# A change to a kernel

A Trainium2 kernel in Tile for eight cores. Each change is traced through the code before it is run; then its result is given, and at the end why.

## The inputs

From the reference program:

~~~python
D_MODEL = 1024
BATCH = 1
SEQ = 2048
DEPTH = 1
CHUNK = 64
HEAD_DIM = 64
CONV_GROUPS = 8
CONV_DIM = CONV_GROUPS * HEAD_DIM
RWKV_HEADS = 8
RWKV_DIM = RWKV_HEADS * HEAD_DIM
MIX_DIM = CONV_DIM + RWKV_DIM
CONV_K = 3
DECAY_RANK = 64
ICLR_RANK = 64
GATE_RANK = 160
D_FF = 2816
RWKV_COLS = 3 * RWKV_DIM + DECAY_RANK + ICLR_RANK + GATE_RANK
IN_COLS = 3 * CONV_DIM + RWKV_COLS
RMS_EPS = 1e-6
GN_EPS = HEAD_DIM * 1e-5
kernel_name = 'hybrid_shortconv_rwkv7_convffn_block'
_drawn_inputs = setup_float32
def setup_float32(seed: int = 0) -> dict:
    key = jax.random.key(0)
    ks = iter(jax.random.split(key, 32))
    nrm = lambda shape, s: jax.random.normal(next(ks), shape, jnp.float32) * s
    L = DEPTH
    return {
        'x': jax.random.normal(next(ks), (BATCH, SEQ, D_MODEL), jnp.float32),
        'pre_mix_g': 1.0 + nrm((L, D_MODEL), 0.02),
        'w_in': nrm((L, D_MODEL, IN_COLS), D_MODEL ** -0.5),
        'conv_a_w': nrm((L, CONV_K, CONV_DIM), 0.5),
        'shift_mu': jax.random.uniform(next(ks), (L, RWKV_COLS), jnp.float32),
        'w0': jax.random.uniform(next(ks), (L, RWKV_DIM), jnp.float32, -6.0, 0.0),
        'w2': nrm((L, DECAY_RANK, RWKV_DIM), 0.1),
        'a0': nrm((L, RWKV_DIM), 0.1),
        'a2': nrm((L, ICLR_RANK, RWKV_DIM), ICLR_RANK ** -0.5),
        'g2': nrm((L, GATE_RANK, RWKV_DIM), GATE_RANK ** -0.5),
        'k_k': 0.85 + nrm((L, RWKV_DIM), 0.02),
        'k_a': 1.0 + nrm((L, RWKV_DIM), 0.02),
        'r_k': nrm((L, RWKV_HEADS, HEAD_DIM), 0.1),
        'lnx_w': 1.0 + nrm((L, RWKV_DIM), 0.02),
        'lnx_b': nrm((L, RWKV_DIM), 0.01),
        'w_out': nrm((L, MIX_DIM, D_MODEL), MIX_DIM ** -0.5),
        'post_mix_g': 1.0 + nrm((L, D_MODEL), 0.02),
        'pre_ffn_g': 1.0 + nrm((L, D_MODEL), 0.02),
        'w_up': nrm((L, D_MODEL, 2 * D_FF), D_MODEL ** -0.5),
        'ffn_conv_w': nrm((L, CONV_K, 2 * D_FF), 0.5),
        'ffn_conv_b': nrm((L, 2 * D_FF), 0.01),
        'w_down': nrm((L, D_FF, D_MODEL), D_FF ** -0.5),
        'post_ffn_g': 1.0 + nrm((L, D_MODEL), 0.02),
    }
def setup_float32(seed=0):
    import zlib
    import numpy as np
    out = dict(_drawn_inputs(seed))
    spreads = {}
    factors = {'w2': 3.252,
     'a0': 3.448,
     'k_k': 15.791,
     'k_a': 5.65,
     'lnx_w': 6.178,
     'lnx_b': 29.639,
     'post_mix_g': 3.467,
     'pre_ffn_g': 3.44,
     'ffn_conv_b': 5.976,
     'post_ffn_g': 17.191}
    for name, (base, spread) in spreads.items():
        noise = np.random.default_rng([zlib.crc32(name.encode()), seed]).standard_normal(out[name].shape)
        drawn = base * np.exp(spread * noise) if base else spread * noise
        out[name] = __import__('jax').numpy.asarray(drawn.astype(out[name].dtype))
    for name, factor in factors.items():
        out[name] = (out[name] * factor).astype(out[name].dtype)
    return out
def setup_inputs():
    return {k: jnp.asarray(v).astype(jnp.bfloat16) for k, v in setup_float32(0).items()}
~~~

## The kernel

This version passes the check below. Parts that the changes do not touch are left out, as marked.

~~~python
import numpy as np
import ml_dtypes
import concourse.bass as bass
from concourse import mybir
from concourse.replica_groups import get_cc_xor_peer_info
BF = mybir.dt.bfloat16
F32 = mybir.dt.float32
ACT = mybir.ActivationFunctionType
ALU = mybir.AluOpType
NCORE = 8
TOK = 256
NIN = 260
NM = 258
LN2 = 0.6931471805599453
def input_shard_spec():
    return {}
C_ID, C_IST, C_CST, C_BON, C_MA, C_MR, C_MP, C_SC, C_ONE, C_END = (
    0, 128, 192, 256, 384, 448, 512, 576, 832, 960)
def _consts():
    c = np.zeros((128, C_END), np.float32)
    c[:, C_ID:C_ID + 128] = np.eye(128)
    i64 = np.eye(64)
# ... lines 23 to 34 left out
def _pidtab():
    tb = np.zeros((8, 128, 17), np.float32)
    for p in range(8):
        tb[p, :, 0] = float(p > 0)
        tb[p, :, 1 + p] = 1.0
        if p > 0:
            tb[p, :, 9 + p - 1] = 1.0
    return tb.reshape(8 * 128, 17)
def kernel(tc, ins, outs):
    nc = tc.nc
    out = outs[0]
    V, S, G, P = nc.vector, nc.scalar, nc.gpsimd, nc.tensor
    cst_d = nc.inline_tensor(_consts(), name="cst_tab")
    pid_d = nc.inline_tensor(_pidtab(), name="pid_tab")
    def mm(o, l, r, start=True, stop=True):
        return P.matmul(o, l, r, start=start, stop=stop, skip_group_check=True)
    def bc(ap, n):
        return ap.unsqueeze(2).to_broadcast(list(ap.shape) + [n])
# ... lines 53 to 58 left out
    A = mid.enter_context(tc.sbuf_pool(name="A", bufs=1))
# ... lines 60 to 64 left out
    x_tm = [A0.tile([128, 1024], BF, name=f"x_tm{i}") for i in range(2)]
    x_h = A0.tile([4, 1024], BF, name="x_h")
    pm = pers.tile([128, 17], F32, name="pm")
    cst = pers.tile([128, C_END], BF, name="cst")
    par1 = pers.tile([128, 128], BF, name="par1")
    par = pers.tile([128, 128], BF, name="par")
    V.memset(par1[:], 0.0)
    V.memset(par[:], 0.0)
    first = S.preload_act_table_set("natural_log_exp_and_others")
# ... lines 74 to 84 left out
    w2p = pers.tile([128, 512], BF, name="w2p")
    a2p = pers.tile([128, 512], BF, name="a2p")
    g2a = pers.tile([128, 512], BF, name="g2a")
    g2b = pers.tile([32, 512], BF, name="g2b")
    V.memset(w2p[64:128, :], 0.0)
    V.memset(a2p[0:64, :], 0.0)
    def prow(eng, t, base, row, name, src, n):
        eng.dma_start(out=t[row:row + n, :], in_=src.rearrange("(n p) -> n p", p=128))
        off[name] = base + row
# ... lines 94 to 103 left out
    def wload(src, shape, pool=wpool, tag="w", bufs=8):
        t = pool.tile([128, 4096], BF, name="wslot", tag=tag, bufs=bufs)
        n = shape[0] * shape[1]
        v = t[:, 0:n].rearrange("p (a b) -> p a b", b=shape[1])
        nc.sync.dma_start(out=v, in_=src)
        return v
    w_in = ins["w_in"][0].rearrange("(k p) c -> p k c", p=128)
    WL = wload(w_in[:, :, 3072:3360], (8, 288))
# ... lines 112 to 119 left out
    def late(src):
        t = wpool.tile([128, 4096], BF, name="wslot", tag="w", bufs=8)
        v = t[:].rearrange("p (a b) -> p a b", b=512)
        wgate.append((v, src))
        return v
    WgB = late(w_in[:, :, 0:512])
# ... lines 126 to 128 left out
    WO = [late(w_o[:, :, i * 512:(i + 1) * 512]) for i in range(2)]
    ident = cst[:, C_ID:C_ID + 128]
    ist = cst[:, C_IST:C_IST + 64]
    censt = cst[:, C_CST:C_CST + 64]
    bones = cst[:, C_BON:C_BON + 128]
    ones = cst[:, C_ONE:C_ONE + 128]
    pf = pers.tile([128, 80], F32, name="pf")
    pd = pers.tile([128, 64], F32, name="pd")
    fc = pers.tile([128, 176], F32, name="fc")
    xT = pers.tile([128, 8, NM], BF, name="xT")
    yT = pers.tile([128, 8, NM], BF, name="yT")
    every = pers.tile([128, 8, 528], BF, name="every")
    mine = pers.tile([128, 528], BF, name="mine")
    ohI = pers.tile([128, 16, 64], BF, name="ohI")
    def PF(name, i):
        return pf[:, off[name] + i:off[name] + i + 1]
    def pm_tile(name="mmp"):
        return psA.tile([128, 512], F32, name=name, tag="ps", bufs=8)
    def pw_tile(name="wkp"):
        return psA.tile([128, 512], F32, name=name, tag="ps", bufs=8)
    xnT = A.tile([128, 8, NIN], BF, name="xnT")
    rkb = A.tile([128, 4, 128], BF, name="rkb")
    sqs = A0.tile([128, 1024], BF, name="sqs")
    xn = [A0.tile([128, 1024], BF, name=f"xn{i}") for i in range(2)]
    xm = A0.tile([4, 1024], BF, name="xm")
    eps_r = pers.tile([128, 1], F32, name="eps_r")
    V.memset(eps_r[:], 1e-6)
    def AF(*args, **kw):
        with tc.issue_after(first.ins):
            return S.activation(*args, **kw)
    pt = psA.tile([128, 32], BF, name="pt", tag="ps", bufs=8)
    P.transpose(pt[:], par1[0:32, :], ident[0:32, 0:32])
    V.tensor_copy(pf[:, 0:32], pt[:])
    mu0 = off["mu"]
    V.tensor_scalar(xm[:], x_h[:], pm[0:4, 0:1], None, ALU.mult)
    tph = psA.tile([128, 8, 4], BF, name="tph", tag="ps", bufs=8)
    for k in range(8):
        P.transpose(tph[:, k, :], xm[:, k * 128:(k + 1) * 128], ident[0:4, 0:4])
    xhT = A0.tile([128, 8, 4], F32, name="xhT")
    V.tensor_copy(xhT[:], tph[:])
    xhq = A0.tile([128, 8, 4], BF, name="xhq")
    V.tensor_tensor(xhq[:], xhT[:], xhT[:], ALU.mult)
    psh = pw_tile()
    for k in range(8):
        mm(psh[:, 0:4], ones, xhq[:, k, :], k == 0, k == 7)
    rh = A0.tile([128, 8], F32, name="rh")
    with tc.manual_schedule(engines={mybir.EngineType.Activation}):
        for i in range(2):
            s1 = A0.tile([128, 4], F32, name=f"s1_{i}")
            AF(sqs[:], x_tm[i][:], ACT.Square, scale=1.0 / 32, accum_out=s1[:, 0:1])
            AF(s1[:, 1:2], s1[:, 0:1], ACT.Ln, bias=eps_r[:])
            AF(s1[:, 2:3], s1[:, 1:2], ACT.Exp, scale=-0.5)
            V.tensor_scalar(xn[i][:], x_tm[i][:], s1[:, 2:3], None, ALU.mult)
        AF(rh[:, 0:4], psh[:, 0:4], ACT.Ln, scale=1.0 / 1024, bias=eps_r[:])
        rmsx = AF(rh[:, 4:8], rh[:, 0:4], ACT.Exp, scale=-0.5)
        tload = S.preload_act_table_set("sigmoid_and_others")
    V.tensor_copy(xT[:, :, 0:2], xhT[:, :, 2:4])
    V.tensor_tensor(xhT[:], xhT[:], bc(pf[:, 0:8], 4), ALU.mult)
    V.tensor_tensor(xnT[:, :, 0:4], xhT[:], rh[:, 4:8].unsqueeze(1).to_broadcast([128, 8, 4]), ALU.mult)
    V.tensor_scalar(pd[:, 0:15], pf[:, mu0:mu0 + 15], -1.0, 1.0, ALU.mult, ALU.add)
    def xT_part(i):
        for hf in range(2):
            tp = psA.tile([128, 4, 128], BF, name="tp", tag="ps", bufs=8)
            for k in range(4):
                kk_ = hf * 4 + k
                P.transpose(tp[:, k, :], x_tm[i][:, kk_ * 128:(kk_ + 1) * 128], ident)
            V.tensor_copy(xT[:, hf * 4:hf * 4 + 4, 2 + i * 128:130 + i * 128], tp[:])
    def xnT_part(i):
        for hf in range(2):
            tp = psA.tile([128, 4, 128], BF, name="tp", tag="ps", bufs=8)
            for k in range(4):
                kk_ = hf * 4 + k
                P.transpose(tp[:, k, :], xn[i][:, kk_ * 128:(kk_ + 1) * 128], ident)
            V.tensor_tensor(xnT[:, hf * 4:hf * 4 + 4, 4 + i * 128:132 + i * 128], tp[:],
                            bc(pf[:, hf * 4:hf * 4 + 4], 128), ALU.mult)
# ... lines 204 to 210 left out
    def proj(w, c0, n):
        ps = pm_tile()
        for k in range(8):
            last = mm(ps[0:n, 0:NIN], w[:, k, c0:c0 + n], xnT[:, k, :], k == 0, k == 7)
        proj.last = last
        return ps
    def shifted(w, c0, n, mi, dst, dve=False):
        ps = proj(w, c0, n)
        t = A1.tile([128, NM], BF, name="sh", tag="sh", bufs=4)
        if dve:
            V.tensor_scalar(t[0:n, :], ps[0:n, 1:1 + NM], pf[0:n, mu0 + mi:mu0 + mi + 1], None, ALU.mult)
        else:
            S.activation(t[0:n, :], ps[0:n, 1:1 + NM], ACT.Copy, scale=pf[0:n, mu0 + mi:mu0 + mi + 1])
        V.scalar_tensor_tensor(dst, ps[0:n, 2:2 + NM], pd[0:n, mi:mi + 1], t[0:n, :], ALU.mult, ALU.add)
    tanhs = []
    def gate_act(fn, o, i_, **kw):
        with tc.issue_after(tload.ins):
            tanhs.append(S.activation(o, i_, fn, **kw))
    manual = contextlib.ExitStack()
    manual.enter_context(tc.manual_schedule(engines={mybir.EngineType.PE}))
    lo = A1.tile([128, NM], BF, name="lo")
    shifted(WL, 0, 128, 12, lo[:])
    gate_mm = proj.last
    gdq = [A1.tile([128, NM], BF, name="gdq0"), A1.tile([32, NM], BF, name="gdq1")]
# ... lines 235 to 238 left out
    sz = A1.tile([128, 4, TOK], F32, name="sz")
    sa = A1.tile([128, 4, NM], BF, name="sa")
    g = A.tile([128, 4, NM], BF, name="g")
    for i in range(4):
        ps = pw_tile()
        mm(ps[:, 0:NM], w2p[:, i * 128:(i + 1) * 128], lo[:])
        gate_act(ACT.Sigmoid, sz[:, i, :], ps[:, 2:NM], bias=PF("w0", i))
        ps = pw_tile()
        mm(ps[:, 0:NM], a2p[:, i * 128:(i + 1) * 128], lo[:])
        gate_act(ACT.Sigmoid, sa[:, i, :], ps[:, 0:NM], bias=PF("a0", i))
    for i in range(2):
        gate_act(ACT.Sigmoid, gdq[i][:], gdq[i][:])
# ... lines 251 to 254 left out
    def AE(*args, **kw):
        with tc.issue_after(lnexp.ins):
            return S.activation(*args, **kw)
    kkb = A.tile([128, 4, 128], BF, name="kkb")
    def params2():
        pt = psA.tile([128, 48], BF, name="pt", tag="ps", bufs=8)
        P.transpose(pt[:], par[0:48, :], ident[0:48, 0:48])
        V.tensor_copy(pf[:, 32:80], pt[:])
        V.tensor_tensor(pd[:, 32:36], pf[:, off["kk"]:off["kk"] + 4], pf[:, off["kk"]:off["kk"] + 4], ALU.mult)
        V.tensor_scalar(pd[:, 28:32], pf[:, off["ka"]:off["ka"] + 4], -1.0, 1.0, ALU.mult, ALU.add)
        for i in range(4):
            V.tensor_scalar(kkb[:, i, :], bones, pd[:, 32 + i:33 + i], None, ALU.mult)
    def params3():
        for i in range(4):
            V.tensor_scalar(rkb[:, i, :], bones, PF("rk", i), None, ALU.mult)
    r = A.tile([128, 4, NM], BF, name="r")
    k = A1.tile([128, 4, NM], BF, name="k")
    v = A.tile([128, 4, NM], BF, name="v")
    bbg = A.tile([128, 4, NM], BF, name="bbg")
    gE = A.tile([128, 4, 4], F32, name="gE")
    Yl = A.tile([128, 4, NM], BF, name="Yl")
    Rt = A.tile([128, 4, NM], BF, name="Rt")
    bias_rn = A.tile([128, 1], F32, name="brn")
    V.memset(bias_rn[:], 16 * LN2)
    HP = [dict() for _ in range(4)]
    j4 = lambda ap: ap.rearrange("p (j t) -> p j t", t=64)
    HB = [slice(0, 64), slice(64, 128)]
    def mb(c0, n):
        return cst[:, c0:c0 + n].unsqueeze(1).to_broadcast([128, 4, n])
    def t1(name, dt=BF, n=TOK, bufs=2):
        return A1.tile([128, n], dt, name=name, tag=name, bufs=bufs)
    DEC = 0.60653065971263342
    def proj_k(i):
        shifted(Wk, i * 128, 128, 4 + i, k[:, i, :], i < 2)
    def scan(i):
        c = t1("c", F32)
        V.tensor_tensor_scan(c[:], cst[:, C_SC:C_SC + 256], sz[:, i, :], 0.0, ALU.mult, ALU.add)
        c3 = j4(c[:])
        E1 = A1.tile([128, 4, 65], BF, name=f"E1_{i}")
        G.memset(E1[:, :, 0:1], 1.0)
        E3 = t1("E3", bufs=4)
        AE(E3[:], c[:], ACT.Exp, scale=DEC)
        AE(E1[:, :, 1:65], c3, ACT.Exp, scale=-DEC)
        AE(gE[:, i, :], c3[:, :, 63], ACT.Exp, scale=-DEC)
        dI = A1.tile([128, TOK], BF, name=f"dI{i}")
        gEb = bc(gE[:, i, :], 64)
        G.tensor_tensor(j4(dI[:]), ist.unsqueeze(1).to_broadcast([128, 4, 64]), gEb, ALU.mult)
        HP[i].update(E1=E1, E3=E3, dI=dI, gEb=gEb)
    def ksquare(i):
        ksq = t1("ksq")
        G.tensor_tensor(ksq[:], k[:, i, 2:NM], k[:, i, 2:NM], ALU.mult)
        HP[i]["ksq"] = ksq
    def prep_k(i):
        d = HP[i]
        E1, E3, gEb = d["E1"], d["E3"], d["gEb"]
        ps = pw_tile()
        mm(ps[:, 0:TOK], kkb[:, i, :], d["ksq"][:])
        ln = t1("ln", F32)
        V.tensor_scalar(ln[:], ps[:, 0:TOK], 1e-24, None, ALU.max)
        AE(ln[:], ln[:], ACT.Ln, scale=float(2.0 ** 32))
        rn = t1("rn")
        AE(rn[:], ln[:], ACT.Exp, scale=-0.5, bias=bias_rn[:])
        kn = t1("kn")
        V.scalar_tensor_tensor(kn[:], k[:, i, 2:NM], PF("kk", i), rn[:], ALU.mult, ALU.mult)
        AR = A.tile([128, 4, 2, 64], BF, name=f"AR{i}")
        Bf, Kf, Bg, Kg, kna = t1("Bf", bufs=4), t1("Kf", bufs=4), t1("Bg", bufs=4), t1("Kg", bufs=4), t1("kna")
        V.tensor_tensor(AR[:, :, 0, :], j4(kn[:]), E1[:, :, 0:64], ALU.mult)
        V.tensor_tensor(kna[:], kn[:], sa[:, i, 2:NM], ALU.mult)
        V.tensor_tensor(Bf[:], kna[:], E3[:], ALU.mult)
        k4 = t1("k4", n=NM, bufs=4)
        V.tensor_scalar(k4[:], sa[:, i, :], PF("ka", i), pd[:, 28 + i:29 + i], ALU.mult, ALU.add)
        V.tensor_tensor(k4[:], k4[:], k[:, i, :], ALU.mult)
        V.tensor_tensor(Kf[:], k4[:, 2:NM], E3[:], ALU.mult)
        G.tensor_tensor(j4(Bg[:]), j4(Bf[:]), gEb, ALU.mult)
        G.tensor_tensor(j4(Kg[:]), j4(Kf[:]), gEb, ALU.mult)
        d.update(AR=AR, Bf=Bf, Kf=Kf, Bg=Bg, Kg=Kg, k4=k4)
    def prep_r(i):
        d = HP[i]
        shifted(Wr, i * 128, 128, i, r[:, i, :])
        V.tensor_tensor(d["AR"][:, :, 1, :], j4(r[:, i, 2:NM]), d["E1"][:, :, 1:65], ALU.mult)
    def prep_v(i):
        shifted(Wv, i * 128, 128, 8 + i, v[:, i, :])
    def scores(i):
        d = HP[i]
        AR, Bf, Kf = d["AR"], d["Bf"], d["Kf"]
        QTB = A.tile([128, 4, 2, 64], BF, name=f"QTB{i}")
        MM_ = A.tile([128, 4, 2, 64], BF, name=f"MM{i}")
        PP = A1.tile([128, 4, 64], BF, name=f"PP{i}", bufs=2)
        QT = A1.tile([128, 4, 2, 64], BF, name=f"QT{i}", bufs=2)
        sq_, sp_, sm_ = pw_tile(), pw_tile(), pw_tile()
        q3 = sq_[:].rearrange("p (j q c) -> p j q c", j=4, c=64)
        m3 = sm_[:].rearrange("p (j q c) -> p j q c", j=4, c=64)
        s3 = sp_[:, 0:256].rearrange("p (j c) -> p j c", c=64)
        for j in range(4):
            for b in HB:
                t0 = j * 64
                mm(q3[b, j], Bf[b, t0:t0 + 64], AR[b, j])
                mm(s3[b, j], AR[b, j, 0, :], Bf[b, t0:t0 + 64])
        V.tensor_tensor(QTB[:].rearrange("p j q c -> p j (q c)"), sq_[:].rearrange("p (j n) -> p j n", j=4),
                        mb(C_MA, 128), ALU.mult)
        V.tensor_tensor(PP[:], s3, mb(C_MP, 64), ALU.mult)
        V.tensor_tensor(QT[:, :, 1, :], QTB[:, :, 0, :], mb(C_IST, 64), ALU.add)
        for j in range(4):
            for b in HB:
                t0 = j * 64
                mm(m3[b, j], Kf[b, t0:t0 + 64], AR[b, j])
        V.tensor_tensor(MM_[:].rearrange("p j q c -> p j (q c)"), sm_[:].rearrange("p (j n) -> p j n", j=4),
                        mb(C_MA, 128), ALU.mult)
        d.update(QTB=QTB, MM=MM_, PP=PP, QT=QT)
    def tokmaj(i):
        d = HP[i]
        AR, Bg, Kg, k4 = d["AR"], d["Bg"], d["Kg"], d["k4"]
        VB = A.tile([128, 2, 4, 64], BF, name=f"VB{i}")
        RX = A.tile([128, 3, 4, 64], BF, name=f"RX{i}")
        ps1, ps2 = pw_tile(), pw_tile()
        p1 = ps1[:].rearrange("p (q j c) -> p q j c", q=2, c=64)
        p2 = ps2[:].rearrange("p (q j c) -> p q j c", q=2, c=64)
        for j in range(4):
            for b in HB:
                t0 = j * 64
                mm(p1[b, 0, j, :], v[b, i, 2 + t0:66 + t0], censt[b, :])
                mm(p1[b, 1, j, :], Bg[b, t0:t0 + 64], ist[b, :])
        for j in range(4):
            for b in HB:
                t0 = j * 64
                mm(p2[b, 0, j, :], AR[b, j, 0, :], ist[b, :])
                mm(p2[b, 1, j, :], Kg[b, t0:t0 + 64], ist[b, :])
        S.copy(VB[:].rearrange("p q j c -> p (q j c)"), ps1[:])
        S.copy(RX[:, 1:3].rearrange("p q j c -> p (q j c)"), ps2[:])
        d.update(VB=VB, RX=RX)
    def bonus_a(i):
        rk = t1("rkk", n=NM)
        G.tensor_tensor(rk[:], r[:, i, :], HP[i]["k4"][:], ALU.mult)
        HP[i]["rkk"] = rk
    def bonus_b(i):
        ps = pw_tile()
        mm(ps[:, 0:NM], rkb[:, i, :], HP[i]["rkk"][:])
        bb = t1("bb", n=NM)
        V.tensor_tensor(bb[:], ps[:, 0:NM], v[:, i, :], ALU.mult)
        V.tensor_scalar(bb[:], bb[:], PF("lb", i), None, ALU.add)
        G.tensor_tensor(bbg[:, i, :], bb[:], g[:, i, :], ALU.mult)
        G.tensor_scalar(g[:, i, :], g[:, i, :], PF("lw", i), None, ALU.mult)
    def mv(i):
        d = HP[i]
        pv = pw_tile()
        pv3 = pv[:, 0:256].rearrange("p (j c) -> p j c", c=64)
        for j in range(4):
            for b in HB:
                mm(pv3[b, j], d["MM"][b, j, 0, :], d["VB"][b, 0, j, :])
        S.copy(d["RX"][:, 0], pv3)
    def level(i, lev):
        d = HP[i]
        QT, PP = d["QT"], d["PP"]
        l1 = pw_tile()
        l13 = l1[:].rearrange("p (j q c) -> p j q c", j=4, c=64)
        if lev < 5:
            l2 = pw_tile()
            l23 = l2[:, 0:256].rearrange("p (j c) -> p j c", c=64)
        if lev == 0:
            QTB = d["QTB"]
            for j in range(4):
                for b in HB:
                    mm(l13[b, j, 0, :], PP[b, j, :], QTB[b, j, 0, :])
                    mm(l23[b, j], QTB[b, j, 0, :], PP[b, j, :])
            PPn = A1.tile([128, 4, 64], BF, name=f"PP{i}", bufs=2)
            V.tensor_copy(PPn[:], l23)
            S.copy(QT[:, :, 0, :], l13[:, :, 0, :])
            d["PP"] = PPn
            return
        for j in range(4):
            for b in HB:
                if lev < 4:
                    mm(l13[b, j], PP[b, j, :], QT[b, j], True, False)
                else:
                    mm(l13[b, j, 1, :], PP[b, j, :], QT[b, j, 1, :], True, False)
                mm(l13[b, j, 1, :], ist[b, :], QT[b, j, 1, :], False, True)
                if lev < 5:
                    mm(l23[b, j], QT[b, j, 0, :], PP[b, j, :])
        QTn = A1.tile([128, 4, 2, 64], BF, name=f"QT{i}", bufs=2)
        if lev < 4:
            S.copy(QTn[:].rearrange("p j q c -> p (j q c)"), l1[:])
        else:
            (S.copy if i % 2 == 0 else V.tensor_copy)(QTn[:, :, 1, :], l13[:, :, 1, :])
        if lev < 5:
            PPn = A1.tile([128, 4, 64], BF, name=f"PP{i}", bufs=2)
            (V.tensor_copy if lev < 4 or i % 2 == 0 else S.copy)(PPn[:], l23)
            d["PP"] = PPn
        d["QT"] = QTn
    def fin_x(i):
        d = HP[i]
        QT, RX = d["QT"], d["RX"]
        xp = pw_tile()
        xp4 = xp[:].rearrange("p (j q c) -> p j q c", j=4, c=64)
        XW = A.tile([128, 4, 2, 64], BF, name=f"XW{i}")
        for j in range(4):
            for b in HB:
                mm(xp4[b, j], QT[b, j, 1, :], RX[b, 0:2, j, :])
        S.copy(XW[:].rearrange("p j q c -> p (j q c)"), xp[:])
        d["XW"] = XW
    def fin_g(i):
        d = HP[i]
        XW, VB, AR, QTB = d["XW"], d["VB"], d["AR"], d["QTB"]
        gp = pw_tile()
        gp3 = gp[:].rearrange("p (q j c) -> p q j c", q=2, c=64)
        GT = A.tile([128, 4, 64], BF, name=f"GT{i}")
        Re = A.tile([128, 4, 64], BF, name=f"Re{i}")
        for j in range(4):
            for b in HB:
                mm(gp3[b, 0, j], XW[b, j, 1, :], VB[b, 1, j, :])
                mm(gp3[b, 1, j], XW[b, j, 1, :], QTB[b, j, 1, :])
        V.tensor_tensor(GT[:], j4(d["dI"][:]), gp3[:, 0], ALU.subtract)
        V.tensor_tensor(Re[:], AR[:, :, 1, :], gp3[:, 1], ALU.subtract)
        d.update(GT=GT, Re=Re)
    fcr = [pers.tile([88, 128], BF, name=f"fcr{i}") for i in range(2)]
    fcw = ins["ffn_conv_w"][0].rearrange("k (n p) -> (k n) p", p=128)
    nc.sync.dma_start(out=fcr[0][:], in_=fcw[0:88, :])
    nc.sync.dma_start(out=fcr[1][0:44, :], in_=fcw[88:132, :])
    nc.sync.dma_start(out=fcr[1][44:88, :], in_=ins["ffn_conv_b"][0].rearrange("(n p) -> n p", p=128))
    gpb = pers.tile([128, 1024], BF, name="gpb")
    nc.sync.dma_start(out=gpb[:], in_=ins["post_ffn_g"][0:1, :].to_broadcast([128, 1024]))
    for v_, src in wgate:
        dma = nc.sync.dma_start(out=v_, in_=src)
        tc.add_manual_dep(dma.ins, gate_mm.ins.name, mybir.DependencyInfo(
            mybir.DependencyClass.Sync, mybir.DependencyReason.DATA), reason="conv weights behind the first projection")
    def gate(i):
        ps = pw_tile()
        mm(ps[:, 0:NM], g2a[:, i * 128:(i + 1) * 128], sgd[0][:], True, False)
        mm(ps[:, 0:NM], g2b[:, i * 128:(i + 1) * 128], sgd[1][:], False, True)
        S.copy(g[:, i, :], ps[:, 0:NM])
    proj_k(0)
    params2()
    ksquare(0)
    scan(0)
    proj_k(1)
    ksquare(1)
    scan(1)
    proj_k(2)
    prep_k(0)
    ksquare(2)
    scan(2)
    prep_r(0)
    prep_k(1)
    proj_k(3)
    ksquare(3)
    scan(3)
    prep_k(2)
    params3()
    prep_v(0)
    scores(0)
    prep_r(1)
    prep_k(3)
    tokmaj(0)
    scores(1)
    prep_v(1)
    mv(0)
    prep_r(2)
    tokmaj(1)
    scores(2)
    bonus_a(0)
    prep_v(2)
    mv(1)
    gate(0)
    prep_r(3)
    bonus_b(0)
    tokmaj(2)
    scores(3)
    bonus_a(1)
    gate(1)
    prep_v(3)
    mv(2)
    bonus_b(1)
    bonus_a(2)
    gate(2)
    level(0, 0)
    level(1, 0)
    tokmaj(3)
    gate(3)
    bonus_a(3)
    mv(3)
    bonus_b(2)
    bonus_b(3)
    level(2, 0)
    level(3, 0)
    V.tensor_tensor(ohI[:], bc(pm[:, 1:17], 64), ist.unsqueeze(1).to_broadcast([128, 16, 64]), ALU.mult)
    zer = A.tile([128, 512], BF, name="zer")
    V.memset(zer[:], 0.0)
    part = A.tile([128, 8, NM], BF, name="part")
    sqx = part
    for dt in range(8):
        G.tensor_tensor(sqx[:, dt, :], xT[:, dt, :], xT[:, dt, :], ALU.mult)
    cv = {}
    def conv_b(i):
        ps = proj(WgB, i * 128, 128)
        gB = A.tile([128, NIN], BF, name="gB", tag="gB", bufs=2)
        S.copy(gB[:], ps[:, 0:NIN])
        cv["gB"] = gB
    def conv_h(i):
        ps = proj(WhA, i * 128, 128)
        u = A.tile([128, NIN], BF, name="u", tag="u", bufs=2)
        V.tensor_tensor(u[:], ps[:, 0:NIN], cv["gB"][:], ALU.mult)
        t0 = A.tile([128, NM], BF, name="t0", tag="t0", bufs=1)
        t1_ = A.tile([128, NM], BF, name="t1", tag="t1", bufs=1)
        t2 = A.tile([128, NM], BF, name="t2", tag="t2", bufs=1)
        V.tensor_scalar(t0[:], u[:, 0:NM], PF("ca", i), None, ALU.mult)
        V.tensor_scalar(t1_[:], u[:, 1:1 + NM], PF("ca", 4 + i), None, ALU.mult)
        V.tensor_scalar(t2[:], u[:, 2:2 + NM], PF("ca", 8 + i), None, ALU.mult)
        V.tensor_tensor(t1_[:], t1_[:], t2[:], ALU.add)
        V.tensor_tensor(t0[:], t0[:], t1_[:], ALU.add)
        cv["t0"] = t0
    def conv_c(i):
        ps = proj(WgC, i * 128, 128)
        V.tensor_tensor(yT[:, i, :], ps[:, 2:2 + NM], cv["t0"][:], ALU.mult)
    def half_out(dt):
        ps = pm_tile()
        for e in range(4):
            mm(ps[:, 0:NM], WO[dt // 4][:, e, (dt % 4) * 128:(dt % 4 + 1) * 128], yT[:, e, :], e == 0, e == 3)
        S.copy(part[:, dt, :], ps[:, 0:NM])
    fillers = []
    for i in range(4):
        fillers += [(conv_b, i), (conv_h, i), (conv_c, i)]
    fillers += [(half_out, dt) for dt in range(8)]
    def fill(n):
        for _ in range(min(n, len(fillers))):
            f, i = fillers.pop(0)
            f(i)
    for lev in range(1, 6):
        for i in range(4):
            level(i, lev)
    for i in range(4):
        fin_x(i)
    fill(1)
    for i in range(4):
        fin_g(i)
    fill(1)
    mv_ = mine[:, 0:512].rearrange("p (q i c) -> p q i c", q=2, c=64)
    mh = mine[:, 512:528].rearrange("p (q i c) -> p q i c", q=2, c=2)
    Sst = {}
    for j in range(4):
        if j < 3:
            Sst[j] = [A.tile([128, 2, 128], BF, name=f"Sst{q}", bufs=3) for q in range(2)]
        prv = Sst.get(j - 1)
        for q in range(2):
            sp = pw_tile()
            sp3 = sp[:, 0:256].rearrange("p (i n) -> p i n", i=2)
            for e in range(2):
                i = 2 * q + e
                d = HP[i]
                for b in HB:
                    mm(sp3[b, e, 0:64], d["VB"][b, 1, j, :], d["XW"][b, j, 0, :], True, False)
# ... lines 604 to 606 left out
                    if j == 0:
                        mm(sp3[b, e, 64:128], d["GT"][b, j, :], ist[b, :])
                    elif j < 3:
                        mm(sp3[b, e, 64:128], d["GT"][b, j, :], prv[q][b, e, 64:128])
                    else:
                        mm(sp3[b, e, 64:128], prv[q][b, e, 64:128], d["GT"][b, j, :])
            cp = V.tensor_copy if q == 0 else S.copy
            if j < 3:
                cp(Sst[j][q][:], sp3)
            else:
                cp(mv_[:, 0, 2 * q:2 * q + 2], sp3[:, :, 64:128])
                cp(mv_[:, 1, 2 * q:2 * q + 2], sp3[:, :, 0:64])
        if j < 3:
            fill(1)
    def outputs(op3, j, c0):
        for i in range(4):
            d = HP[i]
            for b in HB:
                mm(op3[b, 0, i], d["XW"][b, j, 0, :], d["QTB"][b, j, 1, c0:], True, False)
                mm(op3[b, 0, i], d["VB"][b, 0, j, :], d["MM"][b, j, 1, c0:], False, j == 0)
                if j > 0:
                    mm(op3[b, 0, i], Sst[j - 1][i // 2][b, i % 2, 0:64], d["Re"][b, j, c0:], False, True)
                    mm(op3[b, 1, i], Sst[j - 1][i // 2][b, i % 2, 64:128], d["Re"][b, j, c0:])
    op = pw_tile()
    op3 = op[:, 0:16].rearrange("p (q i t) -> p q i t", q=2, t=2)
    outputs(op3, 3, 62)
# ... lines 633 to 638 left out
    for j in range(4):
        op = pw_tile()
        op3 = op[:].rearrange("p (q i t) -> p q i t", q=2, t=64)
        outputs(op3, j, 0)
        V.tensor_copy(Yl[:, :, 2 + j * 64:66 + j * 64], op3[:, 0])
        if j == 0:
            for i in range(4):
                G.tensor_copy(Rt[:, i, 2:66], HP[i]["Re"][:, 0, :])
        else:
            S.copy(Rt[:, :, 2 + j * 64:66 + j * 64], op3[:, 1])
    S0 = A.tile([128, NM], F32, name="S0")
    ps0 = pm_tile()
    for dt in range(8):
        mm(ps0[:, 0:NM], ones, sqx[:, dt, :], dt == 0, dt == 7)
    S.copy(S0[:], ps0[:, 0:NM])
    fill(len(fillers) - 9)
    for i in range(2):
        pt2 = psA.tile([128, 128], BF, name="pt2", tag="ps", bufs=8)
        P.transpose(pt2[:, 0:88], fcr[i][:], ident[0:88, 0:88])
        V.tensor_copy(fc[:, i * 88:(i + 1) * 88], pt2[:, 0:88])
    e1.close()
    e2 = contextlib.ExitStack()
    A2 = e2.enter_context(tc.sbuf_pool(name="A2", bufs=1, reuse_waits="tile"))
    eps_gn = A2.tile([128, 1], F32, name="eps_gn")
    V.memset(eps_gn[:], 64e-5)
    hal = A2.tile([128, 16], F32, name="hal")
    hb = A2.tile([128, 16], BF, name="hb")
    hm = A2.tile([128, 8, 16], F32, name="hm")
    ev = every[:, :, 0:512].rearrange("p r (q i c) -> p r q i c", q=2, c=64)
    sel = pw_tile("sel")
    mm(sel[:], zer[:, 0:128], zer[:], True, False)
    Sc = [ev[:, 0, 1, 2 * q:2 * q + 2] for q in range(2)]
    def select(n, Sc):
        for q in range(2):
            for b in HB:
                mm(sel[b, 128 * q:128 * q + 128], ohI[b, 1 + n, :], Sc[q][b], False, False)
                if n < 6:
                    mm(sel[b, 256 + 128 * q:384 + 128 * q], ohI[b, 9 + n, :], Sc[q][b], False, False)
    for n in range(1, 7):
        Sx = [A2.tile([128, 2, 64], BF, name=f"Sx{q}", bufs=3) for q in range(2)]
        for q in range(2):
            ps = pw_tile()
            p3 = ps[:, 0:128].rearrange("p (i c) -> p i c", c=64)
            for b in HB:
                mm(ps[b, 0:128], ist[b, :], ev[b, n, 1, 2 * q:2 * q + 2], True, False)
            for e in range(2):
                for b in HB:
                    mm(p3[b, e], ev[b, n, 0, 2 * q + e, :], Sc[q][b, e, :], False, True)
            (V.tensor_copy if q == 0 else S.copy)(Sx[q][:], p3)
        select(n - 1, Sc)
        fill(1)
        Sc = [t[:] for t in Sx]
    V.tensor_tensor(hm[:], every[:, :, 512:528], bc(pm[:, 9:17], 16), ALU.mult)
    V.tensor_reduce(hal[:], hm[:].rearrange("p r c -> p c r"), mybir.AxisListType.X, ALU.add)
    V.tensor_copy(hb[:], hal[:])
    V.tensor_copy(Yl[:, :, 0:2], hb[:, 8:16].rearrange("p (i c) -> p i c", c=2))
    select(6, Sc)
    SS = A2.tile([128, 2, 4, 64], BF, name="SS")
    V.tensor_copy(SS[:, 0].rearrange("p i c -> p (i c)"), sel[:, 0:256])
    S.copy(SS[:, 1].rearrange("p i c -> p (i c)"), sel[:, 256:512])
    fill(1)
    yps, ycs, ysqs = [], [], []
    for i in range(4):
        ps = pw_tile()
        mm(ps[:, 0:NM], ident, Yl[:, i, :], True, False)
        for b in HB:
            mm(ps[b, 2:NM], SS[b, 0, i, :], Rt[b, i, 2:NM], False, True)
            mm(ps[b, 0:2], SS[b, 1, i, :], hb[b, 2 * i:2 * i + 2], False, True)
        ysq = A2.tile([128, NM], BF, name="ysq", tag="ysq", bufs=4)
        S.activation(ysq[:], ps[:, 0:NM], ACT.Square)
        yc = A2.tile([128, NM], BF, name="yc", tag="yc", bufs=4)
        V.tensor_tensor(yc[:], ps[:, 0:NM], g[:, i, :], ALU.mult)
        ycs.append(yc)
        ysqs.append(ysq)
    fill(len(fillers))
    for i in range(4):
        yc = ycs[i]
        ps2 = pw_tile()
        mm(ps2[:, 0:NM], bones, ysqs[i][:])
        lnv = A2.tile([128, NM], F32, name="lnv", tag="lnv", bufs=4)
        AE(lnv[:], ps2[:, 0:NM], ACT.Ln, scale=1.0 / 64, bias=eps_gn[:])
        rs = A2.tile([128, NM], BF, name="rs", tag="rs", bufs=4)
        AE(rs[:], lnv[:], ACT.Exp, scale=-0.5)
        V.tensor_tensor(yc[:], yc[:], rs[:], ALU.mult)
        V.tensor_tensor(yT[:, 4 + i, :], yc[:], bbg[:, i, :], ALU.add)
    m_ = wpool.tile([128, 4096], BF, name="m_", tag="w")[:, 0:8 * NM].rearrange("p (k c) -> p k c", c=NM)
    w_up = ins["w_up"][0].rearrange("(k p) c -> p k c", p=128)
    WUg = {}
    WUu = {}
    def upload(q, d, o):
        n = 512 if q < 5 else 256
        d[q] = wload(w_up[:, :, o + q * 512:o + q * 512 + n], (8, n))
    for q in range(2):
        upload(q, WUg, 0)
        upload(q, WUu, 2816)
    mp = A2.tile([128, 8, NM], BF, name="mp")
    prefx = A2.tile([128, 8, NM], BF, name="prefx")
    for dt in range(8):
        V.tensor_scalar(prefx[:, dt, :], xT[:, dt, :], PF("pref", dt), None, ALU.mult)
    r1, r2 = yT[:, 4, :], yT[:, 5, :]
    us = [yT[:, i, :] for i in range(4)]
    evf = every[:].rearrange("p r f -> p (r f)")
    h = evf[:, 0:8 * NM].rearrange("p (k c) -> p k c", c=NM)
    hn = evf[:, 8 * NM:16 * NM].rearrange("p (k c) -> p k c", c=NM)
    sums = [pw_tile(f"sum{e}") for e in range(3)]
    owp = {}
    def outp(dt, es_):
        if dt not in owp:
            owp[dt] = pm_tile()
            mm(owp[dt][:, 0:NM], ident, part[:, dt, :], True, False)
        for e in es_:
            mm(owp[dt][:, 0:NM], WO[dt // 4][:, 4 + e, (dt % 4) * 128:(dt % 4 + 1) * 128], yT[:, 4 + e, :], False, e == 3)
    sq_t = {}
    def evac(dt):
        ps = owp.pop(dt)
        sq1 = A2.tile([128, NM], BF, name="sq1", bufs=3)
        sq2 = A2.tile([128, NM], BF, name="sq2", bufs=3)
        xm_ = A2.tile([128, NM], BF, name="xmm", bufs=3)
        S.activation(sq1[:], ps[:, 0:NM], ACT.Square)
        V.tensor_scalar(m_[:, dt, :], ps[:, 0:NM], PF("post", dt), None, ALU.mult)
        S.activation(sq2[:], m_[:, dt, :], ACT.Square)
        V.tensor_tensor(xm_[:], m_[:, dt, :], xT[:, dt, :], ALU.mult)
        V.tensor_scalar(mp[:, dt, :], m_[:, dt, :], PF("pref", dt), None, ALU.mult)
        sq_t[dt] = (sq1, sq2, xm_)
    def sumup(dt):
        for e in range(3):
            mm(sums[e][:, 0:NM], ones, sq_t[dt][e][:], dt == 0, dt == 7)
# ... lines 766 to 778 left out
    def rstd(src, name, rr):
        lnm = A2.tile([128, NM], F32, name="lnm" + name)
        AE(lnm[:], src, ACT.Ln, scale=1.0 / 1024, bias=eps_r[:])
        return AE(rr, lnm[:], ACT.Exp, scale=-0.5)
    def upmm_(ps, w, c0, src, k):
        mm(ps[:, 0:NM], w[:, k, c0:c0 + 128], src, k == 0, k == 7)
    rstd(sums[0][:, 0:NM], "a", r1)
    first4 = [pm_tile() for _ in range(4)]
    w_ = A2.tile([128, NM], F32, name="ssw")
    hps = {}
    def hpre(dt, E_):
        t = A2.tile([128, NM], BF, name="t", tag="t", bufs=3)
        E_.tensor_tensor(t[:], mp[:, dt, :], r1, ALU.mult)
        hp_ = A2.tile([128, NM], BF, name="hp", tag="hp", bufs=8)
        E_.tensor_tensor(hp_[:], t[:], prefx[:, dt, :], ALU.add)
        hps[dt] = hp_
# ... lines 795 to 822 left out
    B = es.enter_context(tc.sbuf_pool(name="B", bufs=1, reuse_waits="tile"))
    htm = B.tile([128, 2, 1024], BF, name="htm")
    gact = B.tile([128, 22, TOK], BF, name="gact")
    def conv(ps, fi):
        t0 = B.tile([128, TOK], F32, name="c0", tag="c0", bufs=4)
        S.activation(t0[:], ps[:, 2:NM], ACT.Identity, scale=fc[:, 88 + fi:89 + fi], bias=fc[:, 132 + fi:133 + fi])
        t1 = B.tile([128, TOK], F32, name="c1", tag="c1", bufs=4)
        V.scalar_tensor_tensor(t1[:], ps[:, 1:257], fc[:, 44 + fi:45 + fi], t0[:], ALU.mult, ALU.add)
        t2 = B.tile([128, TOK], BF, name="c2", tag="c2", bufs=6)
        V.scalar_tensor_tensor(t2[:], ps[:, 0:256], fc[:, fi:fi + 1], t1[:], ALU.mult, ALU.add)
        return t2
    DN = {}
# ... lines 835 to 840 left out
    def upmm(w, c0):
        ps = psB.tile([128, 512], F32, name="up", tag="up", bufs=8)
        for kq in range(8):
            mm(ps[:, 0:NM], w[:, kq, c0:c0 + 128], hn[:, kq, :], kq == 0, kq == 7)
        return ps
    for fi in range(22):
# ... lines 847 to 851 left out
        gl = B.tile([128, TOK], BF, name="gl", tag="gl", bufs=3)
        S.activation(gl[:], tg[:], ACT.Gelu_apprx_tanh)
        G.tensor_tensor(gact[:, fi, :], gl[:], tu[:], ALU.mult)
        if fi < 8:
            t = B.tile([128, NM], BF, name="hr", tag="hr", bufs=2)
# ... lines 857 to 863 left out
        if fi in (13, 15):
            i = (fi - 13) // 2
            tp = psB.tile([128, 8, 128], BF, name="tpb", tag="up", bufs=8)
# ... lines 867 to 869 left out
    negb = B.tile([128, 1], F32, name="negb")
    G.memset(negb[:], -0.5)
    fe = [wpool.tile([128, 4096], BF, name="fe", tag="w")[:].rearrange("p (r c) -> p r c", r=8) for _ in range(4)]
    for f_ in fe:
        G.memset(f_[:, 1:8, :], 0.0)
    oo = [B.tile([128, 512], BF, name=f"oo{q}") for q in range(4)]
    outv = out[0].rearrange("(r q p) c -> q p r c", q=2, p=128)
    hs = [slice(0, 512), slice(512, 1024)]
    with tc.collective(replica_groups=[list(range(8))], shared_outs=fe, sems=4) as cc:
        for i in range(2):
            pd_ = [psB.tile([128, 512], F32, name="dn", tag="up", bufs=8) for _ in range(2)]
            def down(hf, kq):
                mm(pd_[hf][:], gact[:, kq, i * 128:(i + 1) * 128], DN[kq // 4][:, kq % 4, hs[hf]], kq == 0, kq == 21)
# ... lines 883 to 889 left out
            junk = B.tile([128, 1024], BF, name="junk", tag="junk", bufs=1)
            sx = B.tile([128, 6], F32, name="sx", tag="sx", bufs=2)
            yg = B.tile([128, 1024], BF, name="yg", tag="yg", bufs=2)
# ... lines 893 to 901 left out
            t = B.tile([128, 512], BF, name="ot", tag="ot", bufs=2)
# ... lines 903 to 925 left out
~~~

## The check

Each version is built for the chip and then run in the instruction-level simulator with its race detector on. The run must end, and the outputs must be finite and agree with the reference within bounds. A version can fail by a data race, a semaphore race, a deadlock, NaN or inf, wrong values, a read of memory that it has not written, or a refusal by the build. The simulator fills memory that was never written with NaN and refuses most reads of bytes that still belong to an earlier tile. Tile gives a tile its slot at its first write; tiles of one tag take their slots in the order in which the code first writes them, while other ready work may be reordered; a deadlock over slots is found when the kernel is built.

## Change 1, to the kernel above

~~~diff
--- before.py
+++ after.py
@@ -266,7 +266,7 @@
             V.tensor_scalar(kkb[:, i, :], bones, pd[:, 32 + i:33 + i], None, ALU.mult)
     def params3():
         for i in range(4):
-            V.tensor_scalar(rkb[:, i, :], bones, PF("rk", i), None, ALU.mult)
+            behind(G.tensor_scalar(rkb[:, i, :], bones, PF("rk", i), None, ALU.mult), late_mm[0])
     r = A.tile([128, 4, NM], BF, name="r")
     k = A1.tile([128, 4, NM], BF, name="k")
     v = A.tile([128, 4, NM], BF, name="v")
@@ -302,11 +302,10 @@
         HP[i].update(E1=E1, E3=E3, dI=dI, gEb=gEb)
     def ksquare(i):
         ksq = t1("ksq")
-        G.tensor_tensor(ksq[:], k[:, i, 2:NM], k[:, i, 2:NM], ALU.mult)
+        V.tensor_tensor(ksq[:], k[:, i, 2:NM], k[:, i, 2:NM], ALU.mult)
         HP[i]["ksq"] = ksq
-    def prep_k(i):
-        d = HP[i]
-        E1, E3, gEb = d["E1"], d["E3"], d["gEb"]
+    def norm_k(i):
+        d = HP[i]
         ps = pw_tile()
         mm(ps[:, 0:TOK], kkb[:, i, :], d["ksq"][:])
         ln = t1("ln", F32)
@@ -314,6 +313,10 @@
         AE(ln[:], ln[:], ACT.Ln, scale=float(2.0 ** 32))
         rn = t1("rn")
         AE(rn[:], ln[:], ACT.Exp, scale=-0.5, bias=bias_rn[:])
+        d["rn"] = rn
+    def prep_k(i):
+        d = HP[i]
+        E1, E3, gEb, rn = d["E1"], d["E3"], d["gEb"], d["rn"]
         kn = t1("kn")
         V.scalar_tensor_tensor(kn[:], k[:, i, 2:NM], PF("kk", i), rn[:], ALU.mult, ALU.mult)
         AR = A.tile([128, 4, 2, 64], BF, name=f"AR{i}")
@@ -321,29 +324,31 @@
         V.tensor_tensor(AR[:, :, 0, :], j4(kn[:]), E1[:, :, 0:64], ALU.mult)
         V.tensor_tensor(kna[:], kn[:], sa[:, i, 2:NM], ALU.mult)
         V.tensor_tensor(Bf[:], kna[:], E3[:], ALU.mult)
+        V.tensor_tensor(AR[:, :, 1, :], j4(r[:, i, 2:NM]), E1[:, :, 1:65], ALU.mult)
+        G.tensor_tensor(j4(Bg[:]), j4(Bf[:]), gEb, ALU.mult)
+        d.update(AR=AR, Bf=Bf, Kf=Kf, Bg=Bg, Kg=Kg)
+    def prep_m(i):
+        d = HP[i]
+        E3, gEb, Kf, Kg = d["E3"], d["gEb"], d["Kf"], d["Kg"]
         k4 = t1("k4", n=NM, bufs=4)
-        V.tensor_scalar(k4[:], sa[:, i, :], PF("ka", i), pd[:, 28 + i:29 + i], ALU.mult, ALU.add)
+        S.activation(k4[:], sa[:, i, :], ACT.Identity, scale=PF("ka", i), bias=pd[:, 28 + i:29 + i])
         V.tensor_tensor(k4[:], k4[:], k[:, i, :], ALU.mult)
         V.tensor_tensor(Kf[:], k4[:, 2:NM], E3[:], ALU.mult)
-        G.tensor_tensor(j4(Bg[:]), j4(Bf[:]), gEb, ALU.mult)
         G.tensor_tensor(j4(Kg[:]), j4(Kf[:]), gEb, ALU.mult)
-        d.update(AR=AR, Bf=Bf, Kf=Kf, Bg=Bg, Kg=Kg, k4=k4)
+        d["k4"] = k4
     def prep_r(i):
         d = HP[i]
         shifted(Wr, i * 128, 128, i, r[:, i, :])
-        V.tensor_tensor(d["AR"][:, :, 1, :], j4(r[:, i, 2:NM]), d["E1"][:, :, 1:65], ALU.mult)
     def prep_v(i):
         shifted(Wv, i * 128, 128, 8 + i, v[:, i, :])
-    def scores(i):
-        d = HP[i]
-        AR, Bf, Kf = d["AR"], d["Bf"], d["Kf"]
+    def scores_a(i):
+        d = HP[i]
+        AR, Bf = d["AR"], d["Bf"]
         QTB = A.tile([128, 4, 2, 64], BF, name=f"QTB{i}")
-        MM_ = A.tile([128, 4, 2, 64], BF, name=f"MM{i}")
         PP = A1.tile([128, 4, 64], BF, name=f"PP{i}", bufs=2)
         QT = A1.tile([128, 4, 2, 64], BF, name=f"QT{i}", bufs=2)
-        sq_, sp_, sm_ = pw_tile(), pw_tile(), pw_tile()
+        sq_, sp_ = pw_tile(), pw_tile()
         q3 = sq_[:].rearrange("p (j q c) -> p j q c", j=4, c=64)
-        m3 = sm_[:].rearrange("p (j q c) -> p j q c", j=4, c=64)
         s3 = sp_[:, 0:256].rearrange("p (j c) -> p j c", c=64)
         for j in range(4):
             for b in HB:
@@ -354,13 +359,21 @@
                         mb(C_MA, 128), ALU.mult)
         V.tensor_tensor(PP[:], s3, mb(C_MP, 64), ALU.mult)
         V.tensor_tensor(QT[:, :, 1, :], QTB[:, :, 0, :], mb(C_IST, 64), ALU.add)
+        d.update(QTB=QTB, PP=PP, QT=QT)
+    def scores_b(i):
+        d = HP[i]
+        AR, Kf = d["AR"], d["Kf"]
+        MM_ = A.tile([128, 4, 2, 64], BF, name=f"MM{i}")
+        sm_ = pw_tile()
+        m3 = sm_[:].rearrange("p (j q c) -> p j q c", j=4, c=64)
         for j in range(4):
             for b in HB:
                 t0 = j * 64
                 mm(m3[b, j], Kf[b, t0:t0 + 64], AR[b, j])
-        V.tensor_tensor(MM_[:].rearrange("p j q c -> p j (q c)"), sm_[:].rearrange("p (j n) -> p j n", j=4),
-                        mb(C_MA, 128), ALU.mult)
-        d.update(QTB=QTB, MM=MM_, PP=PP, QT=QT)
+        mmf = MM_[:].rearrange("p j q c -> p j (q c)")
+        S.copy(mmf, sm_[:].rearrange("p (j n) -> p j n", j=4))
+        G.tensor_tensor(mmf, mmf, mb(C_MA, 128), ALU.mult)
+        d["MM"] = MM_
     def tokmaj(i):
         d = HP[i]
         AR, Bg, Kg, k4 = d["AR"], d["Bg"], d["Kg"], d["k4"]
@@ -476,72 +489,43 @@
         dma = nc.sync.dma_start(out=v_, in_=src)
         tc.add_manual_dep(dma.ins, gate_mm.ins.name, mybir.DependencyInfo(
             mybir.DependencyClass.Sync, mybir.DependencyReason.DATA), reason="conv weights behind the first projection")
+    def behind(op, other):
+        tc.add_manual_dep(op.ins, other.ins.name, mybir.DependencyInfo(
+            mybir.DependencyClass.Sync, mybir.DependencyReason.DATA), reason="keep the queue free for what comes first")
     def gate(i):
         ps = pw_tile()
         mm(ps[:, 0:NM], g2a[:, i * 128:(i + 1) * 128], sgd[0][:], True, False)
         mm(ps[:, 0:NM], g2b[:, i * 128:(i + 1) * 128], sgd[1][:], False, True)
         S.copy(g[:, i, :], ps[:, 0:NM])
-    proj_k(0)
-    params2()
-    ksquare(0)
-    scan(0)
-    proj_k(1)
-    ksquare(1)
-    scan(1)
-    proj_k(2)
-    prep_k(0)
-    ksquare(2)
-    scan(2)
-    prep_r(0)
-    prep_k(1)
-    proj_k(3)
-    ksquare(3)
-    scan(3)
-    prep_k(2)
-    params3()
-    prep_v(0)
-    scores(0)
-    prep_r(1)
-    prep_k(3)
-    tokmaj(0)
-    scores(1)
-    prep_v(1)
-    mv(0)
-    prep_r(2)
-    tokmaj(1)
-    scores(2)
-    bonus_a(0)
-    prep_v(2)
-    mv(1)
-    gate(0)
-    prep_r(3)
-    bonus_b(0)
-    tokmaj(2)
-    scores(3)
-    bonus_a(1)
-    gate(1)
-    prep_v(3)
-    mv(2)
-    bonus_b(1)
-    bonus_a(2)
-    gate(2)
-    level(0, 0)
-    level(1, 0)
-    tokmaj(3)
-    gate(3)
-    bonus_a(3)
-    mv(3)
-    bonus_b(2)
-    bonus_b(3)
-    level(2, 0)
-    level(3, 0)
+    late_mm = []
+    def mark():
+        late_mm.append(mm(pw_tile()[:, 0:64], ident, ist))
+    ORDER = """proj_k0 params2 ksquare0 proj_k1 norm_k0 ksquare1 scan0 proj_k2 ksquare2 prep_r0 norm_k1 prep_k0 scan1
+    proj_k3 norm_k2 ksquare3 prep_r1 prep_k1 scan2 scores_a0 norm_k3 prep_r2 prep_k2 prep_v0 scan3 scores_a1 prep_m0 level00
+    tokmaj0 scores_b0 level10 scores_a2 prep_r3 prep_k3 level01 prep_m1 prep_v1 level11
+    scores_b1 tokmaj1 level02 scores_a3 level12 level20 level03 prep_m2 prep_v2 level13 level30
+    tokmaj2 scores_b2 level21 level04 level31 level14 mv0 prep_v3 prep_m3 level22 level05 level32 level15
+    mark params3 gate0 mv1 tokmaj3 scores_b3 level23 fin_x0 level33 fin_x1 bonus_a0 bonus_a1 gate1 mv2 level24 fin_g0 level34 fin_g1
+    gate2 mv3 level25 bonus_b0 level35 gate3 bonus_a2 bonus_a3 fin_x2 bonus_b1 fin_x3 bonus_b2 fin_g2 bonus_b3 fin_g3 mark""".split()
+    stages = dict(proj_k=proj_k, params2=params2, ksquare=ksquare, norm_k=norm_k, scan=scan, prep_r=prep_r, prep_k=prep_k,
+                  prep_v=prep_v, scores_a=scores_a, scores_b=scores_b, prep_m=prep_m, level=level, tokmaj=tokmaj, mv=mv,
+                  mark=mark, params3=params3, gate=gate, fin_x=fin_x, fin_g=fin_g, bonus_a=bonus_a, bonus_b=bonus_b)
+    def run(names):
+        for n_ in names:
+            if n_ in stages:
+                stages[n_]()
+            elif n_[:-2] in stages:
+                stages[n_[:-2]](int(n_[-2]), int(n_[-1]))
+            else:
+                stages[n_[:-1]](int(n_[-1]))
+    run(ORDER)
     V.tensor_tensor(ohI[:], bc(pm[:, 1:17], 64), ist.unsqueeze(1).to_broadcast([128, 16, 64]), ALU.mult)
     zer = A.tile([128, 512], BF, name="zer")
     V.memset(zer[:], 0.0)
     part = A.tile([128, 8, NM], BF, name="part")
     sqx = part
     for dt in range(8):
-        G.tensor_tensor(sqx[:, dt, :], xT[:, dt, :], xT[:, dt, :], ALU.mult)
+        behind(G.tensor_tensor(sqx[:, dt, :], xT[:, dt, :], xT[:, dt, :], ALU.mult), late_mm[1])
     cv = {}
     def conv_b(i):
         ps = proj(WgB, i * 128, 128)
@@ -577,15 +561,6 @@
         for _ in range(min(n, len(fillers))):
             f, i = fillers.pop(0)
             f(i)
-    for lev in range(1, 6):
-        for i in range(4):
-            level(i, lev)
-    for i in range(4):
-        fin_x(i)
-    fill(1)
-    for i in range(4):
-        fin_g(i)
-    fill(1)
     mv_ = mine[:, 0:512].rearrange("p (q i c) -> p q i c", q=2, c=64)
     mh = mine[:, 512:528].rearrange("p (q i c) -> p q i c", q=2, c=2)
     Sst = {}
~~~

### Trace

1. The hunks in order.
 - `params3`: the four `rkb` writes move from V to G, each given an edge to `late_mm[0]`.
 - `ksquare`: G to V, tag `ksq` (2 slots).
 - `prep_k` is split into `norm_k` (PSUM tile, `ln`, `rn`), `prep_k` (`kn`, `AR` both halves, `Bf`, `Bg`) and `prep_m` (`k4` now through ACT Identity, `Kf`, `Kg`).
 - `prep_r` loses its write of `AR[:, :, 1, :]`.
 - `scores` is split into `scores_a` (`QTB`, `PP`, `QT`) and `scores_b` (`MM`: a copy on S, then a mask in place on G).
 - `behind`, `mark`, `late_mm`, `ORDER`, `stages` and `run` replace the list of calls.
 - The `sqx` squares get an edge to `late_mm[1]`.
 - The loops over `level`, `fin_x` and `fin_g`, with two `fill(1)`, go.

2. Does the dispatcher call the intended functions? `params2`, `params3` and `mark` are keys themselves. `level01` misses as a whole; `n_[:-2]` is `level`, so the call is `level(0, 1)`; `level10` is `level(1, 0)`. `proj_k0` gives `proj_` by two characters, not a key, then `proj_k`. `scores_a0` gives `scores_`, `mv0` gives `m`, `fin_x0` gives `fin_`; none is a key, so the one-digit branch runs. Every name resolves.

3. Does each stage find its dictionary entries and data? Head 0: `proj_k0`, `params2` (writes `kkb`, `pd`), `ksquare0`, `norm_k0` (`rn`), `scan0` (`E1`, `E3`, `gEb`), `prep_r0`, `prep_k0`, `scores_a0`, `prep_v0`, `prep_m0`, `level00`, `tokmaj0`, `scores_b0`. `tokmaj` takes `d["k4"]`, set by `prep_m0`. Head 2, a middle one: `prep_r2 prep_k2`, `scores_a2`, `level20`, `prep_m2 prep_v2`, `tokmaj2 scores_b2`, `level21`. Last head: `norm_k3`, `scan3`, `prep_r3 prep_k3`, `scores_a3`, `level30`, `prep_v3 prep_m3`, `tokmaj3 scores_b3`, `mv3`, `level35`, `fin_x3`, `fin_g3`. Heads 0 and 1 have `mv0` and `mv1` ahead of `fin_x0` and `fin_x1`, and head 2 has `mv2`. Levels per head rise 0 to 5: head 1 reads 10, 11, 12, 13, 14, 15; head 3 reads 30 to 35. Nothing is read before its write.

4. `AR[:, :, 1, :]` now comes from `prep_k`, reading `r[:, i, 2:NM]`. `prep_r` precedes `prep_k` for all four heads, and `E1[:, :, 1:65]` comes from `scan`, also earlier. The `scores_a` matmul on `AR[b, j]`, both halves, therefore reads written bytes.

5. Slots of two-buffer tags. `ksq`: tile 2 is written at `ksquare2`, after `norm_k0` has read tile 0; tile 3 at `ksquare3`, after `norm_k1`. `rn` now lives across stages: order of events is rn0, rn1, `prep_k0` reads rn0, rn2, `prep_k1` reads rn1, rn3. Each reuse has its release earlier in the code. `ln`, `kn` and `kna` die within their stages. `Kf`, `Kg` and `k4` have four slots and four tiles.

6. `rkk` differs. `bonus_a0` and `bonus_a1` take both slots; `bonus_b0` frees one, `bonus_a2` takes it, and `bonus_a3` then wants the slot of rkk1, whose reader, the matmul of `bonus_b1`, comes later in the code. Is it a cycle? PE follows code order: `fin_x2`, then `bonus_b1`. `fin_x2` needs `QT` from `level25` and `RX`, not `rkk3`. The `bonus_b1` matmul needs rkk1 (G, earlier), `rkb` (G, earlier) and a PSUM slot. Even if G held at `bonus_a3`, it could hold up at most G work behind it, such as the `bbg` write of `bonus_b1`; the V work that frees its PSUM tile needs `v` and a `bb` slot. `bb` has two slots, and bb1 is the second tile. So PE reaches `bonus_b1`, rkk1 is freed and G goes on. It is a late wait without a loop.

7. PSUM slots: tag `ps`, eight, taken in code order by PE. Each tile but those of `mark` is emptied by V or S ops needing only earlier data. `scores_a` takes two, `scores_b` one, a `level` at most two. For `QT{i}`, level 2 takes the slot of the `scores_a` tile, last read by the level 1 matmuls; for `PP{i}`, level 1 reuses the first tile after level 0 read it. Nothing waits on later PE work.

8. `mark`: `mm(pw_tile()[:, 0:64], ident, ist)` has K=128, M=128, N=64, one bank, start set, operands in `cst`. No one reads the result, so the slot is freed after the matmul itself; the next writer is a PE op on the same queue.

9. `late_mm`: is index 0 filled when `params3` runs? `ORDER` has `mark params3`; yes. The second `mark` ends `ORDER`, before the `sqx` loop uses `late_mm[1]`. The edge runs from the later op to the earlier matmul, in the same argument order as the conv weight DMAs, so `rkb` waits on PE. Nothing on PE before mark 0 needs `rkb`; its first reader, `bonus_b0`, comes after it. The first reader of `sqx` is the `ps0` sum, after mark 1. No cycle.

10. Legality. G gets `rkb` (SBUF bf16, fp32 `[128,1]` scalar), the `MM` mask (SBUF both) and no PSUM, which the Trainium skill forbids to that engine; `sm_` is read by S. ACT Identity with pointer scale and bias computes `scale * in + bias`, which is ka·sa + (1−ka), the old expression. The Trainium skill lists identity as filler in every table set, so order against the `lnexp` load does not matter. `pd[:, 28:32]` is written in `params2`.

11. `MM` in place: S writes all [128, 4, 128], G reads and rewrites the same elements, `mv` and `outputs` read later. Tile orders these by access history. Could the unmasked copy overflow bf16? `E3` is at most about exp(0.607·64), near 7e16, while bf16 has the exponent range of fp32, so the values stay finite. Lines of `_consts` are left out, so whether `C_MA` holds exactly 0 and ±1 is not visible; any other entry would cost one more bf16 rounding at most.

12. Fillers: 20 in all. Two `fill(1)` are gone, so three are used in the state loop on the printed lines, and `fill(len(fillers) - 9)` takes eight instead of six; nine remain as before. With 11 used ahead of that point, all of them conv stages, no `half_out` has overwritten `part` before the `ps0` matmuls read `sqx`. The WAR on `part` is tracked in any case.

13. Weighing: the riskiest new access is the write of rkk3 by `bonus_a3` ahead of the reader of rkk1. It closes because `fin_x2 bonus_b1` on PE need nothing from it. Dictionary order, table set, PSUM turnover and manual edges all close. No fault was found, so the forecast is that the version passes.

Verdict before the run: it passes the check (chance of passing: 84 in 100).

### Result

The version passed the check.

## Why change 1 passed

A near version read memory that it had not written, or went out of bounds:

~~~text
concourse.bass_interp.WorkerFailure: Worker process crashed during simulation: 1 (exit code 1), 2 (exit code 1), 3 (exit code 1), 4 (exit code 1), 5 (exit code 1), 6 (exit code 1), 7 (exit code 1), 8 (exit code 1)
Worker 1 raised RuntimeError: Attempt to read data for sbuf tensor r_350 (id: 56) accessed memory that's uninitialized
(The other workers' errors are in this exception's `raised`, and on stderr.)
~~~

From that version to this one:

~~~diff
--- before.py
+++ after.py
@@ -502,6 +502,6 @@
         late_mm.append(mm(pw_tile()[:, 0:64], ident, ist))
     ORDER = """proj_k0 params2 ksquare0 proj_k1 norm_k0 ksquare1 scan0 proj_k2 ksquare2 prep_r0 norm_k1 prep_k0 scan1
-    proj_k3 norm_k2 ksquare3 prep_k1 prep_r1 scan2 scores_a0 norm_k3 prep_k2 prep_v0 scan3 scores_a1 prep_m0 level00
-    prep_r2 tokmaj0 scores_b0 level10 prep_k3 scores_a2 level01 prep_m1 prep_v1 prep_r3 level11
+    proj_k3 norm_k2 ksquare3 prep_r1 prep_k1 scan2 scores_a0 norm_k3 prep_r2 prep_k2 prep_v0 scan3 scores_a1 prep_m0 level00
+    tokmaj0 scores_b0 level10 scores_a2 prep_r3 prep_k3 level01 prep_m1 prep_v1 level11
     scores_b1 tokmaj1 level02 scores_a3 level12 level20 level03 prep_m2 prep_v2 level13 level30
     tokmaj2 scores_b2 level21 level04 level31 level14 mv0 prep_v3 prep_m3 level22 level05 level32 level15
~~~

The split moved `V.tensor_tensor(AR[:, :, 1, :], j4(r[:, i, 2:NM]), E1[:, :, 1:65], ALU.mult)` out of `prep_r`, right behind the write of `r`, into `prep_k`. Its input is now ready only if `ORDER` calls `prep_r` first for the same head. Tile builds its dependencies from the accesses in the order in which the code issues them: a read issued before the write has no writer to wait for.

The near version breaks exactly that. It has `prep_k1 prep_r1`, `prep_k2` ahead of `prep_r2`, and `prep_k3` ahead of `prep_r3`; only head 0 is right. The simulator stopped on `sbuf tensor r_350` as uninitialized. The message names the tensor but no instruction; the reader is likely the `AR` multiply of head 1, the first misplaced stage.

The passing version differs only in the two lines of `ORDER`: `prep_r1 prep_k1`, `prep_r2 prep_k2` and `prep_r3 prep_k3`. Each head's `shifted(Wr, i * 128, 128, i, r[:, i, :])` therefore comes before the multiply, and the later `scores_a` finds both halves of `AR` written. The deciding rule comes from the check (no read of unwritten memory) and from the code's order of calls.

On a chip. No chip run of this version is shown, and a pass in the simulator leaves that open.

The trace in hindsight. Step 4 decided it: `prep_r` precedes `prep_k` for all four heads, and the near version's message shows what happens otherwise. Step 13 names the `bonus_a3` slot as the riskiest access; the near run shows the moved read of `r` breaking instead.

Step 12 is loose in "With 11 used ahead of that point": on the printed lines three fillers are used before the `ps0` matmuls and the `fill(len(fillers) - 9)` call, and 11 only after it. The first 11 of 20 are conv stages either way, so its conclusion stands.

The pass settles, for the simulator, the slot wait on `rkk` in step 6. It does not show the mask values in `_consts` that step 11 left open, only that any extra bf16 rounding they cause stays within the bounds.

To carry over. When a read is moved from the stage that writes its operand into another stage run from an order list, check for every head that the writer's name comes first in the list, since Tile orders a read only behind writes already issued.
